# A change to a kernel

A Trainium2 kernel in Tile for eight cores. Each change is traced through the code before it is run; then its result is given, and at the end why.

## The inputs

From the reference program:

~~~python
D_MODEL = 1024
BATCH = 1
SEQ = 2048
DEPTH = 1
CHUNK = 64
HEAD_DIM = 64
N_HEADS_A = 8
N_HEADS_B = 8
D_A = N_HEADS_A * HEAD_DIM
D_B = N_HEADS_B * HEAD_DIM
D_MIX = D_A + D_B
N_LEFT_CHUNKS = 8
BAND_CHUNKS = N_LEFT_CHUNKS + 1
REL_CLIP = 128
Q_BLOCK = 128
D_FF = 2816
CONV_WIDTH = 3
LN_EPS = 1e-5
DEEPNORM_ALPHA = (2.0 * DEPTH) ** 0.25
DEEPNORM_BETA = (8.0 * DEPTH) ** -0.25
PROJ_COLS = 3 * D_A + N_HEADS_A + 3 * D_B
SPLITS = (D_A, 2 * D_A, 3 * D_A, 3 * D_A + N_HEADS_A,
          3 * D_A + N_HEADS_A + D_B, 3 * D_A + N_HEADS_A + 2 * D_B)
kernel_name = "hymba_style_fox_chunkband_convffn_deepnorm"
_drawn_inputs = setup_float32
def setup_float32(seed: int = 0) -> dict:
    key = jax.random.key(0)
    ks = jax.random.split(key, 16)
    f32 = jnp.float32
    x = jax.random.normal(ks[0], (BATCH, SEQ, D_MODEL), f32)
    col_scale = np.ones((PROJ_COLS,), np.float32)
    col_scale[2 * D_A:3 * D_A] = DEEPNORM_BETA
    col_scale[SPLITS[5]:] = DEEPNORM_BETA
    w_in = jax.random.normal(ks[1], (DEPTH, D_MODEL, PROJ_COLS), f32) * (D_MODEL ** -0.5) * jnp.asarray(col_scale)
    b_forget = jax.random.uniform(ks[2], (DEPTH, N_HEADS_A), f32, 2.0, 5.0)
    rel_bias = jax.random.normal(ks[3], (DEPTH, N_HEADS_B, 2 * REL_CLIP + 1), f32) * 0.5
    w_out = jax.random.normal(ks[4], (DEPTH, D_MIX, D_MODEL), f32) * (D_MIX ** -0.5) * DEEPNORM_BETA
    ln1_g = 1.0 + 0.05 * jax.random.normal(ks[5], (DEPTH, D_MODEL), f32)
    ln1_b = 0.02 * jax.random.normal(ks[6], (DEPTH, D_MODEL), f32)
    w_up = jax.random.normal(ks[7], (DEPTH, D_MODEL, 2 * D_FF), f32) * (D_MODEL ** -0.5)
    conv_w = jax.random.normal(ks[8], (DEPTH, CONV_WIDTH, 2 * D_FF), f32) * (CONV_WIDTH ** -0.5)
    conv_b = 0.02 * jax.random.normal(ks[9], (DEPTH, 2 * D_FF), f32)
    w_down = jax.random.normal(ks[10], (DEPTH, D_FF, D_MODEL), f32) * (D_FF ** -0.5) * DEEPNORM_BETA
    ln2_g = 1.0 + 0.05 * jax.random.normal(ks[11], (DEPTH, D_MODEL), f32)
    ln2_b = 0.02 * jax.random.normal(ks[12], (DEPTH, D_MODEL), f32)
    return {"x": x, "w_in": w_in, "b_forget": b_forget, "rel_bias": rel_bias, "w_out": w_out,
            "ln1_g": ln1_g, "ln1_b": ln1_b, "w_up": w_up, "conv_w": conv_w, "conv_b": conv_b,
            "w_down": w_down, "ln2_g": ln2_g, "ln2_b": ln2_b}
def setup_float32(seed=0):
    import zlib
    import numpy as np
    out = dict(_drawn_inputs(seed))
    spreads = {}
    factors = {'rel_bias': 7.119, 'conv_b': 6.395, 'ln2_b': 2.892}
    for name, (base, spread) in spreads.items():
        noise = np.random.default_rng([zlib.crc32(name.encode()), seed]).standard_normal(out[name].shape)
        drawn = base * np.exp(spread * noise) if base else spread * noise
        out[name] = __import__('jax').numpy.asarray(drawn.astype(out[name].dtype))
    for name, factor in factors.items():
        out[name] = (out[name] * factor).astype(out[name].dtype)
    return out
def setup_inputs():
    return {k: jnp.asarray(v).astype(jnp.bfloat16) for k, v in setup_float32(0).items()}
~~~

## The kernel

This version passes the check below.

~~~python
import math
import numpy as np
import concourse.bass as bass
import concourse.tile as tile
from concourse import mybir
from concourse.kernels.custom_comms.mesh import tile_mesh_allgather_device
F32 = mybir.dt.float32
BF = mybir.dt.bfloat16
I32 = mybir.dt.int32
AF = mybir.ActivationFunctionType
OP = mybir.AluOpType
ALPHA = 2.0 ** 0.25
EPS = 1e-5
GROUPS = [list(range(8))]
N_PAIR = 22
EARLY = 12
AXES = ("core_a", "core_b", "hbm")
def input_shard_spec():
    return {
        "rel_bias": (None, AXES, None),
        "b_forget": (None, AXES),
    }
def kernel(tc, ins, outs):
    nc = tc.nc
    x = ins["x"][0]
    w_in = ins["w_in"][0]
    w_out = ins["w_out"][0]
    w_up = ins["w_up"][0]
    w_down = ins["w_down"][0]
    out = outs[0][0]
    pid = nc.partition_id()
    KB = 1024
    pools = []
    def pool(**kw):
        p = tc.tile_pool(**kw)
        pools.append(p)
        return p.__enter__()
    man = pool(name="man", bufs=1)
    cst = pool(name="cst", bufs=1)
    wk = pool(name="wk", bufs=2)
    sf = pool(name="sf", bufs=1)
    ps = pool(name="ps", bufs=1, space=bass.MemoryType.PSUM)
    xT = man.tile([128, 8, 2064], BF, name="xT", offset=0)
    wd_a = man.tile([128, 16, 1024], BF, name="wd_a", offset=0)
    wd_b = man.tile([128, 6, 1024], BF, name="wd_b", offset=33 * KB)
    base = 45 * KB
    QA = man.tile([128, 2048], BF, name="QA", offset=base)
    KA = man.tile([128, 2048], BF, name="KA", offset=base + 4 * KB)
    QB = man.tile([128, 2048], BF, name="QB", offset=base + 8 * KB)
    KBt = man.tile([128, 2048], BF, name="KBt", offset=base + 12 * KB)
    V = man.tile([128, 16, 130], BF, name="V", offset=base + 16 * KB)
    QAs, KAs, QBs, KBs = ([t[:, i * 512:(i + 1) * 512] for i in range(4)] for t in (QA, KA, QB, KBt))
    Vs = [V[:, 4 * i:4 * i + 4, :] for i in range(4)]
    base_p = base + 20 * KB + 256
    n_p = 4
    PAs = [man.tile([128, 16, 128], BF, name=f"PA{i}", offset=base_p + i * 5376) for i in range(n_p)]
    PBs = [man.tile([128, 5, 128], BF, name=f"PB{i}", offset=base_p + i * 5376 + 4096) for i in range(n_p)]
    def tl(t4, i):
        return t4[i // 4][:, (i % 4) * 128:(i % 4) * 128 + 128]
    n_late = N_PAIR - EARLY
    late_bytes = n_late * 4 * KB
    end_p = max(base_p + n_p * 5376, base + late_bytes)
    wu_late = [
        man.tile([128, 8, 2, 128], BF, name=f"wul{i}", offset=base + i * 4 * KB) for i in range(n_late)
    ]
    off = (end_p + 31) // 32 * 32
    wo = man.tile([128, 8, 1024], BF, name="wo", offset=off)
    every = man.tile([128, 8, 1024], BF, name="every", offset=off)
    off += 16 * KB
    wu_early = man.tile([128, 8, 2, EARLY * 128], BF, name="wue", offset=off)
    off += EARLY * 4 * KB
    wq = man.tile([128, 8, 128], BF, name="wq", offset=off)
    wk_ = man.tile([128, 8, 128], BF, name="wk_", offset=off + 2 * KB)
    wv = man.tile([128, 8, 129], BF, name="wv", offset=off + 4 * KB)
    rT = man.tile([128, 8, 130], F32, name="rT", offset=off)
    r2s = [man.tile([128, 1024], F32, name=f"r2f{b}", offset=off) for b in range(2)]
    off += 6176
    ident = cst.tile([128, 128], BF, name="ident")
    nc.gpsimd.memset(ident[:], 0.0)
    nc.gpsimd.affine_select(ident[:], ident[:], pattern=[[-1, 128]], compare_op=OP.not_equal, fill=1.0,
                            base=0, channel_multiplier=1)
    tri = cst.tile([128, 128], F32, name="tri")
    nc.gpsimd.memset(tri[:], 1.0)
    nc.gpsimd.affine_select(tri[:], tri[:], pattern=[[1, 128]], compare_op=OP.is_ge, fill=0.0,
                            base=0, channel_multiplier=-1)
    onesf = cst.tile([128, 128], F32, name="onesf")
    nc.gpsimd.memset(onesf[:], 1.0)
    ones_m = cst.tile([128, 128], BF, name="ones_m")
    nc.gpsimd.memset(ones_m[:], 1.0 / 1024.0)
    mhalf = cst.tile([128, 1], F32, name="mhalf")
    nc.gpsimd.memset(mhalf[:], -0.5)
    bias_n = sf.tile([128, 2176], BF, name="bias_n")
    nc.vector.memset(bias_n[:, 0:512], 0.0)
    def wslice(c0, n, reg_mult):
        return w_in[:, bass.ds(pid * reg_mult + c0, n)].rearrange("(k p) c -> p k c", p=128)
    nc.scalar.dma_start(wq[:, :, 0:64], wslice(0, 64, 64))
    nc.scalar.dma_start(wk_[:, :, 0:64], wslice(512, 64, 64))
    nc.scalar.dma_start(wq[:, :, 64:128], wslice(1544, 64, 64))
    nc.scalar.dma_start(wk_[:, :, 64:128], wslice(2056, 64, 64))
    nc.scalar.dma_start(wv[:, :, 0:64], wslice(1024, 64, 64))
    nc.scalar.dma_start(wv[:, :, 64:128], wslice(2568, 64, 64))
    nc.scalar.dma_start(wv[:, :, 128:129], wslice(1536, 1, 1))
    nc.vector.memset(xT[:, :, 0:16], 0.0)
    for h in range(2):
        for kk in range(8):
            nc.sync.dma_start(xT[:, kk, 16 + h * 1024:16 + (h + 1) * 1024],
                              x[h * 1024:(h + 1) * 1024, kk * 128:(kk + 1) * 128], transpose=True)
    bfg = cst.tile([128, 1], BF, name="bfg")
    nc.gpsimd.dma_start(bfg[:], ins["b_forget"][0:1, 0:1].broadcast_to([128, 1]))
    rb_skew = nc.dram_tensor("rb_skew", [128, 400], BF)
    nc.gpsimd.dma_start(rb_skew[:, 0:257], ins["rel_bias"][0].broadcast_to([128, 257]))
    nc.gpsimd.dma_start(rb_skew[:, 257:384], ins["rel_bias"][0, 0:1, 0:127].broadcast_to([128, 127]))
    c_far = cst.tile([128, 1], BF, name="c_far")
    nc.gpsimd.dma_start(c_far[:], ins["rel_bias"][0, 0:1, 256:257].broadcast_to([128, 1]))
    bt_raw = cst.tile([128, 256], BF, name="bt_raw")
    nc.gpsimd.dma_start(bt_raw[:], bass.AP(rb_skew[:, :].tensor, 128, [[399, 128], [1, 256]]))
    BT = cst.tile([128, 256], F32, name="BT")
    nc.gpsimd.tensor_scalar(BT[:], bt_raw[:], c_far[:], None, OP.subtract)
    nc.gpsimd.affine_select(BT[:], BT[:], pattern=[[-1, 256]], compare_op=OP.is_ge, fill=0.0,
                            base=128, channel_multiplier=1)
    nc.gpsimd.memset(BT[64:128, 0:64], -30000.0)
    cwr = cst.tile([44, 4, 128], BF, name="cwr")
    nc.sync.dma_start(cwr[:, 0:3, :], ins["conv_w"][0].rearrange("j (t c) -> t j c", c=128))
    nc.sync.dma_start(cwr[:, 3, :], ins["conv_b"][0].rearrange("(t c) -> t c", c=128))
    lnr = cst.tile([8, 2, 128], BF, name="lnr")
    nc.sync.dma_start(lnr[:, 0, :], ins["ln1_g"][0].rearrange("(t c) -> t c", c=128))
    nc.sync.dma_start(lnr[:, 1, :], ins["ln1_b"][0].rearrange("(t c) -> t c", c=128))
    msk_np = np.ones((8, 128), np.float32)
    msk_np[0] = 0.0
    msk_t = nc.inline_tensor(msk_np, name="halo_mask")
    hmask = cst.tile([128, 1], F32, name="hmask")
    nc.sync.dma_start(hmask[:], msk_t[bass.ds(pid, 1), :].rearrange("a p -> p a"))
    g2 = cst.tile([128, 1024], BF, name="g2")
    b2 = cst.tile([128, 1024], BF, name="b2")
    big = []
    def load(dst, src):
        i = nc.sync.dma_start(dst, src)
        if len(big) >= 2:
            tc.add_manual_dep(i.ins, big[-2].ins.name,
                              mybir.DependencyInfo(mybir.DependencyClass.Sync, mybir.DependencyReason.DATA),
                              reason="pace")
        big.append(i)
    def load_up(f):
        for vg in range(2):
            c0 = vg * 2816 + f * 128
            src = w_up[:, c0:c0 + (256 if f < EARLY else 128)].rearrange("(k p) c -> p k c", p=128)
            if f < EARLY:
                load(wu_early[:, :, vg, f * 128:f * 128 + (256 if f < EARLY else 128)], src)
            else:
                load(wu_late[f - EARLY][:, :, vg, :], src)
    def load_down(f):
        t = wd_a[:, f:f + 2, :] if f < 16 else wd_b[:, f - 16:f - 14, :]
        load(t, w_down[f * 128:(f + 2) * 128, :].rearrange("(k p) c -> p k c", p=128))
    def load_first():
        for c in range(2):
            for hh in range(2):
                load(wo[hh * 64:(hh + 1) * 64, :, c * 512:(c + 1) * 512],
                     w_out[hh * 512:(hh + 1) * 512, c * 512:(c + 1) * 512].rearrange("(r p) c -> p r c", p=64))
        for f in range(0, 8, 2):
            load_up(f)
    def load_second():
        load(g2[:], ins["ln2_g"][0:1, :].broadcast_to([128, 1024]))
        load(b2[:], ins["ln2_b"][0:1, :].broadcast_to([128, 1024]))
        for f in range(0, 8, 2):
            load_down(f)
        for f in range(8, EARLY, 2):
            load_up(f)
            load_down(f)
        for f in range(12, N_PAIR, 2):
            load_down(f)
    cw = cst.tile([128, 4, 44], F32, name="cw")
    ln1 = cst.tile([128, 2, 8], F32, name="ln1")
    def param_transposes():
        cw_ps = ps.tile([128, 4, 64], BF, tag="o", bufs=2, name="cw_ps")
        for j in range(4):
            nc.tensor.transpose(cw_ps[:, j, 0:44], cwr[:, j, :], ident[0:44, 0:44])
        ln_ps = ps.tile([128, 2, 64], BF, tag="o", bufs=2, name="ln_ps")
        for j in range(2):
            nc.tensor.transpose(ln_ps[:, j, 0:8], lnr[:, j, :], ident[0:8, 0:8])
        nc.vector.tensor_scalar(cw[:, :, 0:22], cw_ps[:, :, 0:22], 1.0 / ALPHA, None, OP.mult)
        nc.vector.tensor_copy(cw[:, :, 22:44], cw_ps[:, :, 22:44])
        nc.vector.tensor_copy(ln1[:], ln_ps[:, :, 0:8])
    for i in range(4):
        nc.gpsimd.memset(Vs[i][:, :, 64:65], 1.0)
        nc.gpsimd.memset(Vs[i][:, :, 129:130], 1.0)
        nc.gpsimd.memset(QBs[i][0:64, :], 0.0)
    Fz = cst.tile([128, 16], F32, name="Fz")
    lf = cst.tile([128, 16], F32, name="lf")
    incl = cst.tile([128, 16], F32, name="incl")
    excl = cst.tile([128, 16], F32, name="excl")
    bff = cst.tile([128, 1], F32, name="bff")
    nc.vector.tensor_copy(bff[:], bfg[:])
    fq = cst.tile([128, 2, 70, 16], BF, name="fq")
    nc.vector.memset(fq[:, 0, :, :], 0.0)
    nc.vector.memset(fq[:, 0, 67:70, :], 1.0)
    nc.vector.memset(fq[:, 1, :, :], 0.0)
    nc.vector.memset(fq[:, 1, 64:67, :], -1.0)
    nident = cst.tile([128, 128], BF, name="nident")
    nc.vector.tensor_scalar(nident[:], ident[:], -1.0, None, OP.mult)
    ones16 = cst.tile([128, 16], F32, name="ones16")
    nc.vector.memset(ones16[:], 1.0)
    def qk_mm(i, kk, dq, dk):
        t0 = 16 + i * 512
        nc.tensor.matmul(dq[:], wq[:, kk, :], xT[:, kk, t0:t0 + 512], start=kk == 0, stop=kk == 7)
        nc.tensor.matmul(dk[:], wk_[:, kk, :], xT[:, kk, t0:t0 + 512], start=kk == 0, stop=kk == 7)
    def v_mm(t, kk, dst, first):
        t0 = 16 + t * 128
        nc.tensor.matmul(dst, xT[:, kk, t0:t0 + 128], wv[:, kk, :], start=(kk == 0 and first), stop=kk == 7,
                         skip_group_check=True)
    def qk_out(i, dq, dk):
        nc.scalar.activation(QAs[i][0:64, :], dq[0:64, :], AF.Copy, scale=0.125)
        nc.vector.tensor_copy(KBs[i][:], dk[:])
        nc.scalar.activation(QBs[i][64:128, :], dq[64:128, :], AF.Copy, scale=0.125)
        nc.scalar.copy(KAs[i][0:64, :], dk[0:64, :])
    def v_out(t0, n, src):
        i, u = divmod(t0, 4)
        nc.vector.tensor_copy(Vs[i][:, u:u + n, :].rearrange("p t (a c) -> p t a c", a=2)[:, :, :, 0:64],
                              src.rearrange("p t (a c) -> p t a c", a=2))
    def proj_first():
        s_q = [ps.tile([128, 512], F32, tag="s", bufs=4, name=f"pq{c}") for c in range(2)]
        s_k = [ps.tile([128, 512], F32, tag="s", bufs=4, name=f"pk{c}") for c in range(2)]
        v_d = [ps.tile([128, 512], F32, tag="d", bufs=2, name=f"pv{c}") for c in range(2)]
        v_d.append(ps.tile([128, 512], F32, tag="o", bufs=2, name="pv2"))
        f1 = ps.tile([128, 8], F32, tag="o", bufs=2, name="f1")
        lag = 4
        for kk in range(8 + lag):
            if kk < 8:
                for c in range(2):
                    qk_mm(c, kk, s_q[c], s_k[c])
            if kk >= lag:
                for t in range(8):
                    v_mm(t, kk - lag, v_d[t // 3][:, (t % 3) * 129:(t % 3) * 129 + 129], t % 3 == 0)
        for c in range(2):
            qk_out(c, s_q[c], s_k[c])
        for g in range(3):
            src = v_d[g][:, 0:387].rearrange("p (t c) -> p t c", c=129)
            n = 3 if g < 2 else 2
            nc.vector.tensor_scalar(Fz[:, g * 3:g * 3 + n], src[:, 0:n, 128], bff[:], None, OP.add)
        for kk in range(8):
            for t in range(8):
                t0 = 16 + (8 + t) * 128
                nc.tensor.matmul(f1[:, t:t + 1], xT[:, kk, t0:t0 + 128], wv[:, kk, 128:129],
                                 start=kk == 0 and t == 0, stop=kk == 7, skip_group_check=True)
        nc.vector.tensor_scalar(Fz[:, 8:16], f1[:], bff[:], None, OP.add)
        for g in range(3):
            src = v_d[g][:, 0:387].rearrange("p (t c) -> p t c", c=129)
            n = min(3, 8 - g * 3)
            t0 = g * 3
            m = min(n, 4 - t0 % 4)
            v_out(t0, m, src[:, 0:m, 0:128])
            if m < n:
                v_out(t0 + m, n - m, src[:, m:n, 0:128])
    def proj_quarter(i):
        dq = ps.tile([128, 512], F32, tag="d", bufs=2, name=f"pq{i}")
        dk = ps.tile([128, 512], F32, tag="d", bufs=2, name=f"pk{i}")
        for kk in range(8):
            qk_mm(i, kk, dq, dk)
        qk_out(i, dq, dk)
        v0 = ps.tile([128, 512], F32, tag="d", bufs=2, name=f"pv{i}")
        for t in range(4):
            t0 = 16 + (4 * i + t) * 128
            for kk in range(8):
                nc.tensor.matmul(v0[:, t * 128:(t + 1) * 128], xT[:, kk, t0:t0 + 128], wv[:, kk, 0:128],
                                 start=kk == 0, stop=kk == 7)
        v_out(4 * i, 4, v0[:].rearrange("p (t c) -> p t c", c=128))
    def cum_chain():
        ab = wk.tile([128, 16], F32, name="ab", bufs=1)
        nc.scalar.activation(ab[:], Fz[:], AF.Abs)
        ex = wk.tile([128, 16], F32, name="ex", bufs=1)
        nc.scalar.activation(ex[:], ab[:], AF.Exp, scale=-1.0)
        lg = wk.tile([128, 16], F32, name="lg", bufs=1)
        nc.scalar.activation(lg[:], ex[:], AF.Ln, bias=1.0)
        nc.vector.scalar_tensor_tensor(lf[:], Fz[:], 0.0, lg[:], OP.min, OP.subtract)
        nc.vector.tensor_tensor_scan(incl[:], ones16[:], lf[:], 0.0, OP.mult, OP.add)
        nc.vector.tensor_tensor(excl[:], incl[:], lf[:], OP.subtract)
        c_ps = ps.tile([128, 16], F32, tag="o", bufs=2, name="c_ps")
        nc.tensor.matmul(c_ps[:], tri[:], lf[:], start=True, stop=False)
        nc.tensor.matmul(c_ps[:], onesf[:], excl[:], start=False, stop=True)
        nc.vector.tensor_copy(fq[:, 0, 64, :], c_ps[:])
        r1 = wk.tile([128, 16], F32, name="r1", bufs=1)
        nc.vector.tensor_tensor(r1[:], c_ps[:], fq[:, 0, 64, :], OP.subtract)
        nc.vector.tensor_copy(fq[:, 0, 65, :], r1[:])
        nc.vector.tensor_tensor(fq[:, 0, 66, :], r1[:], fq[:, 0, 65, :], OP.subtract)
        nc.vector.tensor_copy(fq[:, 1, 67:70, :], fq[:, 0, 64:67, :])
    def augment(i):
        for a, dst, idn in ((0, QAs[i], ident), (1, KAs[i], nident)):
            aug = ps.tile([128, 512], F32, tag="o", bufs=2, name=f"aug{i}{a}")
            for t in range(4):
                nc.tensor.matmul(aug[0:70, t * 128:(t + 1) * 128], fq[:, a, :, i * 4 + t], idn[:],
                                 start=True, stop=True)
            if a == 0:
                nc.vector.tensor_copy(dst[64:70, :], aug[64:70, :])
            else:
                nc.scalar.copy(dst[64:70, :], aug[64:70, :])
    xres = cst.tile([128, 8, 2, 130], BF, name="xres")
    def take_residual(b):
        nc.gpsimd.tensor_copy(xres[:, :, b, :], xT[:, :, bass.ds(pid * 128 + (b * 1024 + 14), 130)])
    ys = [cst.tile([128, 8, 130], BF, name=f"ys{b}") for b in range(2)]
    yr = [cst.tile([128, 8, 130], BF, name=f"yr{b}") for b in range(2)]
    nc.vector.memset(ys[0][:, 0, 0:2], 0.0)
    recs = [cst.tile([128, 8, 2], F32, name=f"recs{b}") for b in range(2)]
    def attention(qt):
        qa = tl(QAs, qt)
        qb = tl(QBs, qt)
        PA = PAs[qt % n_p]
        PB = PBs[qt % n_p]
        for g in range(0, qt + 1, 4):
            n = min(4, qt + 1 - g)
            s = ps.tile([128, 512], F32, tag="s", bufs=4, name="sA")
            for i in range(n):
                kt = g + i
                nc.tensor.matmul(s[:, i * 128:(i + 1) * 128], tl(KAs, kt)[0:70, :], qa[0:70, :],
                                 start=True, stop=True)
            nc.scalar.activation(PA[:, g:g + n, :].rearrange("p a b -> p (a b)"), s[:, 0:n * 128], AF.Exp)
        nc.gpsimd.affine_select(PA[:, qt, :], PA[:, qt, :], pattern=[[1, 128]], compare_op=OP.is_ge, fill=0.0,
                                base=0, channel_multiplier=-1)
        kts = [qt - i for i in range(5) if qt - i >= 0]
        s = ps.tile([128, 512], F32, tag="s", bufs=4, name="sB")
        near = kts[:2]
        for i, kt in enumerate(near):
            nc.tensor.matmul(s[:, i * 128:(i + 1) * 128], tl(KBs, kt), qb,
                             start=True, stop=True)
        nn = len(near) * 128
        nc.vector.tensor_tensor(s[:, 0:nn], s[:, 0:nn], BT[:, 0:nn], OP.add)
        nc.scalar.activation(PB[:, 0:len(near), :].rearrange("p a b -> p (a b)"), s[:, 0:nn], AF.Exp)
        far = kts[2:]
        if far:
            s2 = ps.tile([128, 512], F32, tag="s", bufs=4, name="sB2")
            for i, kt in enumerate(far):
                nc.tensor.matmul(s2[:, i * 128:(i + 1) * 128], tl(KBs, kt), qb,
                                 start=True, stop=True)
            nc.scalar.activation(PB[:, 2:2 + len(far), :].rearrange("p a b -> p (a b)"), s2[:, 0:len(far) * 128], AF.Exp)
        if len(kts) == 5:
            nc.gpsimd.memset(PB[0:64, 4, 64:128], 0.0)
        o = ps.tile([128, 2, 128], F32, tag="o", bufs=2, name="o")
        for kt in range(qt + 1):
            nc.tensor.matmul(o[:, 0, 0:65], PA[:, kt, :], Vs[kt // 4][:, kt % 4, 0:65], start=kt == 0, stop=kt == qt)
        for i, kt in enumerate(kts):
            nc.tensor.matmul(o[:, 1, 0:65], PB[:, i, :], Vs[kt // 4][:, kt % 4, 65:130], start=i == 0, stop=i == len(kts) - 1)
        b, S = divmod(qt, 8)
        rec = recs[b][:, S, :].unsqueeze(2)
        nc.vector.reciprocal(rec, o[:, :, 64:65])
        y = wk.tile([128, 2, 64], BF, name="y")
        nc.vector.scalar_tensor_tensor(y[:], o[:, :, 0:64], 1.0 / ALPHA, rec.broadcast_to([128, 2, 64]),
                                       OP.mult, OP.mult)
        yt = ps.tile([128, 128], BF, tag="o", bufs=2, name="yt")
        nc.tensor.transpose(yt[:], y[:].rearrange("p a b -> p (a b)"), ident[:])
        nc.vector.tensor_copy(ys[b][:, S, 2:130], yt[:])
        if qt < 15:
            b1, S1 = divmod(qt + 1, 8)
            nc.vector.tensor_copy(ys[b1][:, S1, 0:2], yt[:, 126:128])
    R_LO, R_HI, NEG = 1e-20, 1e20, -1e30
    ENGS = [mybir.EngineType.PE, mybir.EngineType.Activation, mybir.EngineType.DVE, mybir.EngineType.Pool, mybir.EngineType.SP]
    bads = {}
    def count_unsafe(b):
        r = recs[b][:].rearrange("p a b -> p (a b)")
        lo = wk.tile([128, 16], F32, name="lo", bufs=1)
        nc.vector.tensor_scalar(lo[:], r, R_LO, None, OP.is_ge)
        cnt = wk.tile([128, 1], F32, name="cnt", bufs=1)
        nc.vector.scalar_tensor_tensor(lo[:], r, R_HI, lo[:], OP.is_le, OP.mult, accum_out=cnt[:])
        tot = ps.tile([1, 1], F32, tag="o", bufs=2, name="tot")
        nc.tensor.matmul(tot[:], cnt[:], onesf[:, 0:1], start=True, stop=True)
        bads[b] = cst.tile([1, 1], I32, name=f"bad{b}")
        nc.vector.tensor_scalar(bads[b][:], tot[:], -1.0, 2048.0, OP.mult, OP.add)
    def f32_halves(t):
        v = t[:].rearrange("p a b -> p (a b)").bitcast(F32)
        return v[:, 0:512], v[:, 512:1024]
    qa_c = sf.tile([128, 128], BF, name="qa_c")
    qb_c = sf.tile([128, 128], BF, name="qb_c")
    mx = sf.tile([128, 4], F32, name="mx")
    nm = sf.tile([128, 1], F32, name="nm")
    pos = sf.tile([128, 3, 16], F32, name="pos")
    lim = sf.tile([128, 3], F32, name="lim")
    rec_s = sf.tile([128, 2, 1], F32, name="rec_s")
    y_s = sf.tile([128, 2, 64], BF, name="y_s")
    def safe_batch(b):
        s_sb, msk = f32_halves(PAs[2])
        col, rest = f32_halves(PAs[3])
        near, identf = rest[:, 0:256], rest[:, 256:384]
        Pn = PAs[1]
        PT = PAs[0]
        nc.gpsimd.iota(col, pattern=[[1, 512]], base=0, channel_multiplier=0,
                       allow_small_or_imprecise_dtypes=True)
        for j, (cm, base_, extra) in enumerate(((1, 1, 0.0), (0, 64, 64.0), (0, -512, 64.0))):
            nc.gpsimd.iota(pos[:, j, :], pattern=[[128, 16]], base=base_, channel_multiplier=cm,
                           allow_small_or_imprecise_dtypes=True)
            if extra:
                nc.vector.tensor_scalar(pos[64:128, j, :], pos[64:128, j, :], extra, None, OP.add)
        nc.vector.tensor_copy(identf, ident[:])
        nats = []
        for i in range(2):
            t = ps.tile([128, 128], F32, tag="o", bufs=2, name="nat")
            nc.tensor.matmul(t[:], BT[:, i * 128:(i + 1) * 128], identf, start=True, stop=True)
            nats.append(t)
        for i in range(2):
            nc.vector.tensor_copy(near[:, (1 - i) * 128:(2 - i) * 128], nats[i][:])
        with tc.For_i(0, 8, 1) as iv:
            qt = iv + 8 * b
            nc.vector.tensor_copy(qa_c[0:70, :], QA[0:70, bass.ds(qt * 128, 128)])
            nc.vector.tensor_copy(qb_c[:], QB[:, bass.ds(qt * 128, 128)])
            nc.vector.memset(bias_n[:], 0.0)
            nc.vector.tensor_copy(bias_n[:, bass.ds(qt * 128, 256)], near)
            o = ps.tile([128, 2, 128], F32, tag="o", bufs=2, name="o_s")
            for a in range(2):
                def logits(g):
                    ks = slice(g * 512, (g + 1) * 512)
                    s_ = ps.tile([128, 512], F32, tag="s", bufs=4, name="s_n")
                    if a == 0:
                        nc.tensor.matmul(s_[:], qa_c[0:70, :], KA[0:70, ks], start=True, stop=True)
                    else:
                        nc.tensor.matmul(s_[:], qb_c[:], KBt[:, ks], start=True, stop=True)
                    nc.vector.tensor_scalar(lim[:], pos[:, :, bass.ds(qt, 1)].rearrange("p a b -> p (a b)"),
                                            -512.0 * g, None, OP.add)
                    nc.vector.tensor_scalar(msk, col, lim[:, a:a + 1], NEG, OP.is_ge, OP.mult)
                    nc.vector.tensor_tensor(s_sb, s_[:], msk, OP.add)
                    if a == 1:
                        nc.vector.tensor_scalar(msk, col, lim[:, 2:3], NEG, OP.is_lt, OP.mult)
                        nc.vector.tensor_tensor(s_sb, s_sb, msk, OP.add)
                        nc.vector.tensor_tensor(s_sb, s_sb, bias_n[:, 128 + g * 512:640 + g * 512], OP.add)
                for g in range(4):
                    logits(g)
                    nc.vector.tensor_reduce(mx[:, g:g + 1], s_sb, mybir.AxisListType.X, OP.max)
                nc.vector.tensor_reduce(nm[:], mx[:], mybir.AxisListType.X, OP.max)
                nc.vector.tensor_scalar(nm[:], nm[:], -1.0, None, OP.mult)
                for g in range(4):
                    logits(g)
                    nc.scalar.activation(Pn[:, 4 * g:4 * g + 4, :].rearrange("p a b -> p (a b)"), s_sb, AF.Exp,
                                         bias=nm[:])
                    tp = ps.tile([128, 4, 128], BF, tag="s", bufs=4, name="tp")
                    for j in range(4):
                        nc.tensor.transpose(tp[:, j, :], Pn[:, 4 * g + j, :], ident[:])
                    nc.vector.tensor_copy(PT[:, 4 * g:4 * g + 4, :], tp[:])
                for kt in range(16):
                    nc.tensor.matmul(o[:, a, 0:65], PT[:, kt, :], V[:, kt, a * 65:a * 65 + 65],
                                     start=kt == 0, stop=kt == 15)
            nc.vector.reciprocal(rec_s[:], o[:, :, 64:65])
            nc.vector.scalar_tensor_tensor(y_s[:], o[:, :, 0:64], 1.0 / ALPHA, rec_s[:].broadcast_to([128, 2, 64]),
                                           OP.mult, OP.mult)
            yt = ps.tile([128, 128], BF, tag="o", bufs=2, name="yt_s")
            nc.tensor.transpose(yt[:], y_s[:].rearrange("p a b -> p (a b)"), ident[:])
            nc.vector.tensor_copy(ys[b][:, bass.ds(iv, 1), 2:130].rearrange("p a b -> p (a b)"), yt[:])
        nc.vector.tensor_copy(ys[b][:, 1:8, 0:2], ys[b][:, 0:7, 128:130])
        if b == 0:
            nc.vector.tensor_copy(ys[1][:, 0, 0:2], ys[0][:, 7, 128:130])
    def guard(b):
        n_bad = nc.values_load(bads[b][:], engines=ENGS, min_val=0, max_val=2048)
        with tc.If(n_bad > 0):
            safe_batch(b)
    def exchange(b):
        with tc.collective(replica_groups=GROUPS, shared_outs=[yr[b][:]], sems=1) as cc:
            (recv,) = cc.sems
            inc = cc.remote_dma_broadcast_einops(yr[b][:], ys[b][:], remote_sem=recv,
                                                 rearrange="R p S f -> S p R f")
            cc.wait_inc(recv, inc, acquire=[yr[b][:]])
    def rsqrt(dst, v, shape):
        sh = wk.tile(shape, I32, name=f"rs_i{shape[1]}", bufs=1)
        nc.vector.tensor_scalar(sh[:], v.bitcast(I32), 1, None, OP.logical_shift_right)
        yi = wk.tile(shape, I32, name=f"rs_y{shape[1]}", bufs=1)
        nc.vector.tensor_scalar(yi[:], sh[:], -1.0, float(0x5F3759DF), OP.mult, OP.add)
        cur = yi[:].bitcast(F32)
        for it in range(2):
            a = wk.tile(shape, F32, name=f"rs_a{shape[1]}", bufs=1)
            nc.vector.tensor_tensor(a[:], cur, cur, OP.mult)
            nc.vector.scalar_tensor_tensor(a[:], a[:], -0.5, v, OP.mult, OP.mult)
            nxt = dst if it == 1 else wk.tile(shape, F32, name=f"rs_n{shape[1]}{it}", bufs=1)[:]
            nc.vector.scalar_tensor_tensor(nxt, a[:], 1.5, cur, OP.add, OP.mult)
            cur = nxt
    EPS_S = EPS / (ALPHA * ALPHA)
    x1T = [cst.tile([128, 8, 130], BF, name=f"x1T{b}") for b in range(2)]
    def outproj_ln(b):
        rbf = wk.tile([128, 8, 130], BF, tag="rbf", name="rbf", bufs=1)
        for g in range(3):
            n = 3 if g < 2 else 2
            op = ps.tile([128, 3, 130], F32, tag="o", bufs=2, name="op")
            for i in range(n):
                m = g * 3 + i
                for R in range(8):
                    nc.tensor.matmul(op[:, i, :], wo[:, R, m * 128:(m + 1) * 128], yr[b][:, R, :],
                                     start=R == 0, stop=False)
                nc.tensor.matmul(op[:, i, :], ident[:], xres[:, m, b, :], start=False, stop=True)
            nc.scalar.copy(rT[:, g * 3:g * 3 + n, :], op[:, 0:n, :])
            nc.vector.tensor_copy(rbf[:, g * 3:g * 3 + n, :], op[:, 0:n, :])
        mean = ps.tile([128, 130], F32, tag="o", bufs=2, name="mean")
        for m in range(8):
            nc.tensor.matmul(mean[:], ones_m[:], rbf[:, m, :], start=m == 0, stop=m == 7)
        sq = wk.tile([128, 8, 130], BF, tag="rbf", name="sq", bufs=1)
        for h in range(2):
            hs = slice(4 * h, 4 * h + 4)
            nc.vector.tensor_tensor(rT[:, hs, :], rT[:, hs, :], mean[:].unsqueeze(1).broadcast_to([128, 4, 130]),
                                    OP.subtract)
            nc.scalar.activation(sq[:, hs, :], rT[:, hs, :], AF.Square)
        var = ps.tile([128, 130], F32, tag="o", bufs=2, name="var")
        for m in range(8):
            nc.tensor.matmul(var[:], ones_m[:], sq[:, m, :], start=m == 0, stop=m == 7)
        rstd = wk.tile([128, 130], F32, name="rstd", bufs=1)
        ve = wk.tile([128, 130], F32, name="ve", bufs=1)
        nc.vector.tensor_scalar(ve[:], var[:], EPS_S, None, OP.add)
        rsqrt(rstd[:], ve[:], [128, 130])
        for h in range(2):
            hs = slice(4 * h, 4 * h + 4)
            nc.vector.tensor_tensor(rT[:, hs, :], rT[:, hs, :], rstd[:].unsqueeze(1).broadcast_to([128, 4, 130]),
                                    OP.mult)
            for m in range(4 * h, 4 * h + 4):
                if m % 2:
                    nc.gpsimd.tensor_scalar(x1T[b][:, m, :], rT[:, m, :], ln1[:, 0, m:m + 1], ln1[:, 1, m:m + 1],
                                            OP.mult, OP.add)
                else:
                    nc.scalar.activation(x1T[b][:, m, :], rT[:, m, :], AF.Identity, scale=ln1[:, 0, m:m + 1],
                                         bias=ln1[:, 1, m:m + 1])
        if b == 0:
            nc.vector.tensor_scalar(x1T[b][:, :, 0:2], x1T[b][:, :, 0:2], hmask[:], None, OP.mult)
    def wup_tile(kk, vg, f):
        if f < EARLY:
            return wu_early[:, kk, vg, f * 128:(f + 1) * 128]
        return wu_late[f - EARLY][:, kk, vg, :]
    def wdn_tile(f, n):
        t = wd_a[:, f, :] if f < 16 else wd_b[:, f - 16, :]
        return t[:, n * 512:(n + 1) * 512]
    def load_late():
        for f in range(EARLY, N_PAIR):
            load_up(f)
    LAG = 3
    def ffn(b):
        acc = [ps.tile([128, 512], F32, tag="d", bufs=2, name=f"acc{b}{n}") for n in range(2)]
        hs = {}
        for m in range(8):
            nc.tensor.matmul(acc[m // 4][:, (m % 4) * 128:(m % 4) * 128 + 128], x1T[b][:, m, 2:130], ident[:],
                             start=m % 4 == 0, stop=False, skip_group_check=True)
        def up(f):
            u = ps.tile([128, 2, 130], F32, tag="s", bufs=4, name="u")
            for vg in range(2):
                for kk in range(8):
                    nc.tensor.matmul(u[:, vg, :], wup_tile(kk, vg, f), x1T[b][:, kk, :], start=kk == 0, stop=kk == 7)
            t = wk.tile([128, 2, 128], F32, name="cv", bufs=3)
            for vg in range(2):
                ch = vg * 22 + f
                nc.scalar.activation(t[:, vg, :], u[:, vg, 2:130], AF.Identity, scale=cw[:, 2, ch:ch + 1],
                                     bias=cw[:, 3, ch:ch + 1])
                nc.vector.scalar_tensor_tensor(t[:, vg, :], u[:, vg, 1:129], cw[:, 1, ch:ch + 1], t[:, vg, :],
                                               OP.mult, OP.add)
                nc.vector.scalar_tensor_tensor(t[:, vg, :], u[:, vg, 0:128], cw[:, 0, ch:ch + 1], t[:, vg, :],
                                               OP.mult, OP.add)
            ge = wk.tile([128, 128], F32, name="ge", bufs=3)
            nc.scalar.activation(ge[:], t[:, 1, :], AF.Gelu_apprx_tanh)
            h = wk.tile([128, 128], BF, name="h", bufs=6)
            nc.vector.tensor_tensor(h[:], t[:, 0, :], ge[:], OP.mult)
            hs[f] = h
        def down(f):
            for n in range(2):
                nc.tensor.matmul(acc[n][:], hs[f][:], wdn_tile(f, n), start=False, stop=f == N_PAIR - 1,
                                 skip_group_check=True)
        for f in range(N_PAIR):
            if b == 0 and f == 13:
                outproj_ln(1)
            up(f)
            if f >= LAG:
                down(f - LAG)
        for f in range(N_PAIR - LAG, N_PAIR):
            down(f)
        r2 = r2s[b]
        st = wk.tile([128, 2, 6], F32, name="st")
        for n in range(2):
            nc.vector.bn_stats(st[:, n, :], acc[n][:])
        mv = wk.tile([128, 2], F32, name="mv")
        nc.vector.bn_aggr(mv[:], st[:].rearrange("p a b -> p (a b)"))
        rstd = wk.tile([128, 1], F32, name="rstd2")
        nc.vector.tensor_scalar(rstd[:], mv[:, 1:2], EPS_S, None, OP.add)
        nc.gpsimd.tensor_tensor(rstd[:], rstd[:], mhalf[:], OP.pow)
        ot = wk.tile([128, 1024], BF, name="ot", bufs=1)
        for n in range(2):
            ns = slice(n * 512, (n + 1) * 512)
            nc.vector.scalar_tensor_tensor(r2[:, ns], acc[n][:], mv[:, 0:1], g2[:, ns], OP.subtract, OP.mult)
            nc.vector.scalar_tensor_tensor(ot[:, ns], r2[:, ns], rstd[:], b2[:, ns], OP.mult, OP.add)
        tile_mesh_allgather_device(tc, every[:], ot[:], "R p f -> S p R f", replica_groups=GROUPS)
        nc.sync.dma_start(out[b * 1024:(b + 1) * 1024, :].rearrange("(r p) f -> p r f", p=128), every[:])
    with tc.manual_schedule(engines={mybir.EngineType.PE}):
        warm = ps.tile([128, 512], F32, tag="o", bufs=2, name="warm")
        for _ in range(16):
            nc.tensor.matmul(warm[:], ones_m[:], bias_n[:, 0:512], start=True, stop=True)
        proj_first()
    load_first()
    take_residual(0)
    cum_chain()
    augment(0)
    augment(1)
    for qt in range(4):
        attention(qt)
    proj_quarter(2)
    augment(2)
    for qt in range(4, 8):
        attention(qt)
    count_unsafe(0)
    proj_quarter(3)
    take_residual(1)
    load_second()
    param_transposes()
    guard(0)
    exchange(0)
    augment(3)
    for qt in range(8, 14):
        attention(qt)
    outproj_ln(0)
    for qt in range(14, 16):
        attention(qt)
    count_unsafe(1)
    guard(1)
    exchange(1)
    load_late()
    ffn(0)
    ffn(1)
    for p in reversed(pools):
        p.__exit__(None, None, None)
~~~

## The check

Each version is built for the chip and then run in the instruction-level simulator with its race detector on. The run must end, and the outputs must be finite and agree with the reference within bounds. A version can fail by a data race, a semaphore race, a deadlock, NaN or inf, wrong values, a read of memory that it has not written, or a refusal by the build. The simulator fills memory that was never written with NaN and refuses most reads of bytes that still belong to an earlier tile. Tile gives a tile its slot at its first write; tiles of one tag take their slots in the order in which the code first writes them, while other ready work may be reordered; a deadlock over slots is found when the kernel is built. The race detector takes semaphore waits and drains, with what follows from them, as order. Queue order serves between TensorE's matmuls and transposes, except in the row-tile case below; on another engine it does not order a compute instruction's write after an earlier compute instruction's read, whatever the distance. It also counts as data races, when nothing orders them, two engines on one PSUM bank and 32-partition quadrant, reads included; two matmuls from different row tiles of one tiling mode into one bank and quadrant; and two Pool instructions in which different Q7 cores both read or both write the same 16 partitions, the cores being counted from each operand's start partition. A wait on an engine's compute instruction covers its earlier compute instructions. Most reads of SBUF or PSUM bytes last written under another tensor's name are refused, padding included.

## Change 1, to the kernel above

~~~diff
--- before.py
+++ after.py
@@ -349,7 +349,7 @@
         if qt < 15:
             b1, S1 = divmod(qt + 1, 8)
             nc.vector.tensor_copy(ys[b1][:, S1, 0:2], yt[:, 126:128])
-    R_LO, R_HI, NEG = 1e-20, 1e20, -1e30
+    R_LO, R_HI, NEG = 1e10, 1e20, -1e30
     ENGS = [mybir.EngineType.PE, mybir.EngineType.Activation, mybir.EngineType.DVE, mybir.EngineType.Pool, mybir.EngineType.SP]
     bads = {}
     def count_unsafe(b):
@@ -417,12 +417,12 @@
                         nc.vector.tensor_scalar(msk, col, lim[:, 2:3], NEG, OP.is_lt, OP.mult)
                         nc.vector.tensor_tensor(s_sb, s_sb, msk, OP.add)
                         nc.vector.tensor_tensor(s_sb, s_sb, bias_n[:, 128 + g * 512:640 + g * 512], OP.add)
-                for g in range(4):
+                for g in range(2 * b + 2):
                     logits(g)
                     nc.vector.tensor_reduce(mx[:, g:g + 1], s_sb, mybir.AxisListType.X, OP.max)
-                nc.vector.tensor_reduce(nm[:], mx[:], mybir.AxisListType.X, OP.max)
+                nc.vector.tensor_reduce(nm[:], mx[:, 0:2 * b + 2], mybir.AxisListType.X, OP.max)
                 nc.vector.tensor_scalar(nm[:], nm[:], -1.0, None, OP.mult)
-                for g in range(4):
+                for g in range(2 * b + 2):
                     logits(g)
                     nc.scalar.activation(Pn[:, 4 * g:4 * g + 4, :].rearrange("p a b -> p (a b)"), s_sb, AF.Exp,
                                          bias=nm[:])
@@ -430,9 +430,9 @@
                     for j in range(4):
                         nc.tensor.transpose(tp[:, j, :], Pn[:, 4 * g + j, :], ident[:])
                     nc.vector.tensor_copy(PT[:, 4 * g:4 * g + 4, :], tp[:])
-                for kt in range(16):
+                for kt in range(8 * b + 8):
                     nc.tensor.matmul(o[:, a, 0:65], PT[:, kt, :], V[:, kt, a * 65:a * 65 + 65],
-                                     start=kt == 0, stop=kt == 15)
+                                     start=kt == 0, stop=kt == 8 * b + 7)
             nc.vector.reciprocal(rec_s[:], o[:, :, 64:65])
             nc.vector.scalar_tensor_tensor(y_s[:], o[:, :, 0:64], 1.0 / ALPHA, rec_s[:].broadcast_to([128, 2, 64]),
                                            OP.mult, OP.mult)
~~~

### Trace

1. Hunks in order.
 - `R_LO` goes from 1e-20 to 1e10. It is used in `count_unsafe` (`lo`, `cnt`, `tot`, `bads`).
 - The maximum loop runs `range(2 * b + 2)`: `s_n` tiles (tag "s"), `mx[:, g:g+1]`.
 - The reduce reads `mx[:, 0:2 * b + 2]`.
 - The exp/transpose loop has the same range: `Pn`, `PT`, `tp`.
 - The value matmul runs `range(8 * b + 8)` with `stop=kt == 8 * b + 7`, on `PT`, `V`, `o_s`.

2. What does `R_LO` do? `recs` holds reciprocals of softmax sums, with no sum near 1e-10 on these inputs. `is_ge 1e10` gives 0 and `cnt` is 0 per partition, so `tot` is 0. `bads` = 0 * -1 + 2048 = 2048, within `max_val=2048`. `tc.If(n_bad > 0)` is now taken for both batches on every core, so the body is executed and overwrites `ys`. Its correctness now decides the result.

3. Trips: b=0 gives g = 0, 1 (keys 0..1023), kt = 0..7, stop at 7. b=1 gives g = 0..3, kt = 0..15, stop at 15. Batch 0 holds qt 0..7, whose last query is 1023. The causal limit is at most 1024, and the chunk limit for qt=7 is 960 or 1024. No allowed key is dropped.

4. Does the body read something unwritten at `guard(0)`? `augment(3)` comes after it, so KA[64:70, 1536:2048] is unwritten there. With g at most 1 the read is `KA[0:70, 0:1024]`, filled by `proj_first`, `augment(0)` and `augment(1)`. `KBt`, `QB` (rows 0:64 by memset) and V tiles 0..7 with their ones columns are also written. At `guard(1)` `augment(3)` has been issued, so all four groups exist. The shortened loop is what closes this.

5. Scratch: `mx[:, 0:2]` is written for g = 0, 1 and the reduce reads just that. `PT[:, 0:8]` is copied from `tp` and kt reads 0..7. For b=1 the reads are mx 0:4 and PT 0:16, all written. The float views of `PAs[2]` and `PAs[3]` are 4096 bytes = 1024 fp32, two halves of 512, under the same tensor name. `near` and `identf` take 384 columns of the second half. `bias_n` is zeroed whole each trip, and reads end at 128+1024=1152 or 2176, its width.

6. Are the masks right? `pos[:, 0]` = 128qt + p + 1, masked where col >= it: causal. `pos[:, 1]` = 128qt + 64, +64 for the upper half: chunk end. `pos[:, 2]` = 128qt - 512, +64 for the upper half: eight left chunks, matching `memset(PB[0:64, 4, 64:128])`. Each is shifted by -512g. For qt=0 the group g=1 is wholly masked, about -1e30, and exp with the group 0 maximum gives 0. No row is wholly masked, so the sum is at least about 1.

7. Bias: the matmul of `BT` with `identf` gives BT transposed. i=0 lands in `near[:, 128:256]` and i=1 in 0:128. Placed at column 128qt and read at 128+k, they cover keys 128qt-128 to 128qt+127. For qt=0 the first half falls in the unread pad. `bias_n` is bf16, so a bias of magnitude 8 to 16 moves by at most 0.03. That is a few per cent on a few weights, diluted by residual and layernorm. It is a small error, though the bound itself is not printed.

8. Halo columns: the loop writes `ys[b][:, iv, 2:130]`. After it, 1:8 take the previous tile's 128:130, and b=0 sets `ys[1][:, 0, 0:2]` from tile 7. This equals the fast path's `yt[:, 126:128]`. `attention(8)` later writes only 2:130 of that tile.

9. PSUM: one trip holds `o_s` and `yt_s`, two slots of tag "o"; the `nat` tiles are consumed before the loop. `s_n` and `tp` rotate over four slots, each read by VectorE before reuse. The a=1 group's start clears bits in the bank of a=0, but that group has finished by TensorE order, and the data stay. Banks used by two engines are ordered by dependencies on the tile.

10. Could the executed loop disturb in-flight loads or `exchange(0)`? Its back edge is a drain plus all-engine barriers. `load_second` writes `wd_a`, `wd_b`, `wu_early`, `g2`, `b2`, none read in the body. `exchange(0)` reads `ys[0]`, while `safe_batch(1)` writes `ys[1]`. `exchange(b)` is after `guard(b)` and depends on `ys[b]`. `load_late` overwrites QA..PA bytes after `guard(1)`, and those dependencies are tracked. How the collective's semaphore relates to the loop reset is not printed.

11. Weighing: the safe path now runs always, and the shortened ranges match what is written. The riskiest access is KA in batch 0, closed by `for g in range(2 * b + 2)`. The remaining doubts are the bf16 bias rounding and unseen loop plumbing. A pass is forecast.

Verdict before the run: it passes the check (chance of passing: 83 in 100).

### Result

The version passed the check.

## Why change 1 passed

A near version read memory that it had not written, or went out of bounds:

~~~text
concourse.bass_interp.WorkerFailure: Worker process crashed during simulation: 1 (exit code 1), 2 (exit code 1), 3 (exit code 1), 4 (exit code 1), 5 (exit code 1), 6 (exit code 1), 7 (exit code 1), 8 (exit code 1)
Worker 1 raised RuntimeError: Attempt to read data for sbuf tensor KA_120 (id: 10) accessed memory that's partially uninitialized
(The other workers' errors are in this exception's `raised`, and on stderr.)
~~~

From that version to this one:

~~~diff
--- before.py
+++ after.py
@@ -418,10 +418,10 @@
                         nc.vector.tensor_tensor(s_sb, s_sb, msk, OP.add)
                         nc.vector.tensor_tensor(s_sb, s_sb, bias_n[:, 128 + g * 512:640 + g * 512], OP.add)
-                for g in range(4):
+                for g in range(2 * b + 2):
                     logits(g)
                     nc.vector.tensor_reduce(mx[:, g:g + 1], s_sb, mybir.AxisListType.X, OP.max)
-                nc.vector.tensor_reduce(nm[:], mx[:], mybir.AxisListType.X, OP.max)
+                nc.vector.tensor_reduce(nm[:], mx[:, 0:2 * b + 2], mybir.AxisListType.X, OP.max)
                 nc.vector.tensor_scalar(nm[:], nm[:], -1.0, None, OP.mult)
-                for g in range(4):
+                for g in range(2 * b + 2):
                     logits(g)
                     nc.scalar.activation(Pn[:, 4 * g:4 * g + 4, :].rearrange("p a b -> p (a b)"), s_sb, AF.Exp,
@@ -431,7 +431,7 @@
                         nc.tensor.transpose(tp[:, j, :], Pn[:, 4 * g + j, :], ident[:])
                     nc.vector.tensor_copy(PT[:, 4 * g:4 * g + 4, :], tp[:])
-                for kt in range(16):
+                for kt in range(8 * b + 8):
                     nc.tensor.matmul(o[:, a, 0:65], PT[:, kt, :], V[:, kt, a * 65:a * 65 + 65],
-                                     start=kt == 0, stop=kt == 15)
+                                     start=kt == 0, stop=kt == 8 * b + 7)
             nc.vector.reciprocal(rec_s[:], o[:, :, 64:65])
             nc.vector.scalar_tensor_tensor(y_s[:], o[:, :, 0:64], 1.0 / ALPHA, rec_s[:].broadcast_to([128, 2, 64]),
~~~

`R_LO` of 1e10 makes `bads` 2048 in both batches, so `tc.If(n_bad > 0)` runs `safe_batch` each time. The dangerous moment is `guard(0)`, which stands before `augment(3)`. By then `proj_quarter(3)` has written rows 0:64 of `KA` for the last quarter, but rows 64:70 of columns 1536:2048 have no writer yet. With `range(4)`, g = 3 issues `KA[0:70, ks]` over exactly those columns. The near version did so, and its message says `KA_120` is "partially uninitialized".

`for g in range(2 * b + 2)` stops batch 0 at g = 1, columns 0:1024, whose rows 64:70 come from `augment(0)` and `augment(1)`. Batch 1 keeps all four groups, and `augment(3)` precedes `guard(1)`. The masks make this exact: the largest causal limit and the largest chunk limit in batch 0 are both 1024, so the dropped groups were wholly masked.

The other shortened ranges must follow the loop. `mx[:, 0:2 * b + 2]` reads only columns written, and in batch 0 `range(8 * b + 8)` reads only `PT` tiles 0..7; tiles 8..15 have no writer yet at `guard(0)`. `stop=kt == 8 * b + 7` closes the group. The refusal of unwritten reads is the check's rule; the coverage follows from the code.

On a chip. No chip run of this version is shown, and a pass in the simulator leaves that open.

The trace in hindsight. The forecast was right. Step 4 decided it: it named rows 64:70 of columns 1536:2048 and the shortened loop, and the near version's message names `KA`, though not the rows or columns; those follow from the code. Step 3 showed that no allowed key is lost, and step 5 that `mx` and `PT` are read only where written. The result settles, in the simulator, two doubts left open: the bf16 rounding of `bias_n` in step 7 stays within the bounds, and the loop beside the loads and `exchange(0)` in step 10 raised no race. Step 10 rested there on loop and collective plumbing that is not printed.

To carry over. When a change forces a rarely taken path to run, list what each buffer it reads has received by that point in program order; when a loop there is shortened, check that the reduce, the matmul range and its `stop` shrink with it and that the dropped part was fully masked.
